# A change to a kernel

A Trainium2 kernel in Tile. Each change is traced through the code before it is run; then its result is given, and at the end why.

## The inputs

From the reference program:

~~~python
D_MODEL = 1024
BATCH = 1
SEQ = 2048
DEPTH = 1
DEC_BATCH = 8
DEC_SEQ = 1
PAST_LEN = 8192
PAGE_SIZE = 128
HEAD_DIM = 64
ATT_HEADS = 8
KV_HEADS = 4
GROUP = ATT_HEADS // KV_HEADS
ATT_WIDTH = ATT_HEADS * HEAD_DIM
KV_WIDTH = KV_HEADS * HEAD_DIM
IDX_HEADS = 8
IDX_DIM = 32
TOPK = 256
POOL_WINDOWS = (2, 4, 8, 16)
N_POOL_GROUPS = 4
POOL_GROUP_DIM = 64
POOL_WIDTH = N_POOL_GROUPS * POOL_GROUP_DIM
POOL_STATE = 15
MEM_HEADS = 4
MEM_WIDTH = MEM_HEADS * HEAD_DIM
N_MEM = 256
MIX_WIDTH = ATT_WIDTH + POOL_WIDTH + MEM_WIDTH
D_FF = 2816
CONV_WIDTH = 3
NUM_BUCKETS = 32
MAX_DISTANCE = 2048
QB = 128
EPS = 1e-6
IN_SIZES = (ATT_WIDTH, KV_WIDTH, KV_WIDTH, IDX_HEADS * IDX_DIM, IDX_DIM, IDX_HEADS, POOL_WIDTH, MEM_WIDTH)
N_IN = sum(IN_SIZES)
kernel_name = 'hymba_dsa_pool_memory_decoder_step'
~~~

The reference program's inputs, by name, type and shape:

~~~text
x_prompt: float32 [1, 2048, 1024]
x_sample: float32 [8, 1, 1024]
mem_prompt: float32 [1, 256, 1024]
cache_k: float32 [1, 640, 128, 4, 64]
cache_v: float32 [1, 640, 128, 4, 64]
cache_idx_k: float32 [1, 640, 128, 32]
cache_mem_k: float32 [1, 8, 256, 4, 64]
cache_mem_v: float32 [1, 8, 256, 4, 64]
state_pool: float32 [1, 8, 15, 256]
state_conv: float32 [1, 8, 2, 5632]
page_table: int32 [8, 64]
rel_bias: float32 [32, 8]
norm1_g: float32 [1, 1024]
w_in: float32 [1, 1024, 1832]
q_norm_g: float32 [1, 64]
k_norm_g: float32 [1, 64]
mem_norm_g: float32 [1, 1024]
w_mem_kv: float32 [1, 1024, 512]
mq_norm_g: float32 [1, 64]
mk_norm_g: float32 [1, 64]
w_pool: float32 [1, 4, 64, 64]
pool_scale: float32 [1, 256]
w_out: float32 [1, 1024, 1024]
norm2_g: float32 [1, 1024]
w_up: float32 [1, 1024, 5632]
conv_w: float32 [1, 3, 5632]
conv_b: float32 [1, 5632]
w_down: float32 [1, 2816, 1024]
~~~

## The kernel

This version passes the check below. Parts that the changes do not touch are left out, as marked.

~~~python
import math
from contextlib import ExitStack, contextmanager
import numpy as np
import concourse.bass as bass
import concourse.tile as tile
from concourse import mybir
from concourse._compat import with_exitstack
F32 = mybir.dt.float32
F32R = mybir.dt.float32r
BF = mybir.dt.bfloat16
I32 = mybir.dt.int32
U32 = mybir.dt.uint32
AF = mybir.ActivationFunctionType
OP = mybir.AluOpType
AX = mybir.AxisListType
PSUM = bass.MemoryType.PSUM
DRAM = bass.MemoryType.DRAM
# ... lines 18 to 21 left out
TQ = 128
S = 2048
NB = S // TQ
D = 1024
KC = D // 128
NS = 8
HD = 64
FF = 2816
NF = FF // 128
TABW = 2176
MAGIC = float(0x5F3759DF)
TGT = 252.5
ITERS = 7
# ... lines 35 to 41 stand in the diff
CUT = 8
BY_DVE = 13
MEM_AT = (3, 7, 11, 15)
BY_V, BY_S = (2, 3, 4, 5, 6, 7, 8, 12), (9, 10, 11, 13, 14, 15)
COLS = BY_V + BY_S
CTX = {"schedule_with_timeline_sim": True}
def search_consts():
# ... lines 49 to 51 left out
    for j, b in enumerate(COLS):
        for p in range(128):
            n = b * TQ + p + 1
            z = nd.inv_cdf(1.0 - TGT / n)
            lo, hi = z - 0.8, z + 0.8
            o[p, :, j] = z, lo, hi, n * (1.0 - nd.cdf(lo)) - TGT, n * (1.0 - nd.cdf(hi)) - TGT
# ... lines 58 to 68 left out
def tile_decoder(ctx, tc, I, O, C):
    nc = tc.nc
    (y_p, y_s, k_p, v_p, ik_p, pool_p, conv_p, mk_p, mv_p, k_s, v_s, ik_s, pool_s, conv_s) = O
    dma = nc.sync.dma_start
    @contextmanager
    def later(n):
        tc.cur_priority += n
        yield
        tc.cur_priority -= n
    def pool(name, bufs=1, side="left", stack=ctx, **kw):
        if kw.get("space") != DRAM:
            kw["reuse_waits"] = "tile"
        return stack.enter_context(tc.tile_pool(name=name, bufs=bufs, side=side, **kw))
    cst = pool("cst")
    dram = pool("dram", space=DRAM)
    small = pool("small", bufs=4)
    ident = cst.tile([128, 128], F32, name="ident")
    nc.vector.memset(ident, 1.0)
    nc.gpsimd.affine_select(ident, ident, pattern=[[1, 128]], compare_op=OP.is_equal, fill=0.0,
# ... lines 88 to 91 left out
    for r in range(2):
        nc.vector.tensor_copy(two[64 * r:64 * r + 64], ident[64 * r:64 * r + 64, 64 * r:64 * r + 64])
# ... lines 94 to 100 left out
    with tc.tile_pool(name="vps", bufs=1, side="right", space=PSUM) as vps, tc.tile_pool(name="vsb", bufs=1) as vsb:
        n1 = vsb.tile([KC, 128], F32, name="n1")
        dma(n1, I["norm1_g"][0].rearrange("(n c) -> n c", c=128))
# ... lines 104 to 121 left out
    g1 = lambda k: vcol[:, k:k + 1]
# ... lines 123 to 128 left out
    def bcast_rows(dst, src, n, p=128):
        dma(dst, bass.AP(tensor=src.tensor, offset=src.offset, ap=[[0, p], [1, n]]))
# ... lines 131 to 148 left out
    sS_d = dram.tile([128, 4, 129], F32, name="sS_d")
# ... lines 150 to 162 left out
        v.tensor_scalar(x, ss, scale, EPS, op0=OP.mult, op1=OP.add)
        v.tensor_scalar(y.bitcast(I32), x.bitcast(I32), -0.5, MAGIC, op0=OP.mult, op1=OP.add)
        for _ in range(3):
# ... lines 166 to 175 left out
        v.tensor_scalar(x, ss, scale, EPS, op0=OP.mult, op1=OP.add)
        v.tensor_scalar(y.bitcast(I32), x.bitcast(I32), -0.5, MAGIC, op0=OP.mult, op1=OP.add)
        for _ in range(3):
# ... lines 179 to 183 left out
    def split_psum(ps, hi, lo):
        nc.scalar.activation(hi, ps, AF.Copy)
        nc.vector.tensor_tensor(lo, ps, hi.bitcast(F32), op=OP.subtract)
    def split_w(raw, hi, lo, g):
        nc.scalar.activation(hi, raw, AF.Copy, scale=g)
        nc.vector.scalar_tensor_tensor(lo, raw, g, hi.bitcast(F32), op0=OP.mult, op1=OP.subtract)
    def split_g(raw, hi, lo, g):
        nc.gpsimd.tensor_tensor(hi, raw, g.to_broadcast(raw.shape), op=OP.mult)
        nc.vector.scalar_tensor_tensor(lo, raw, g, hi.bitcast(F32), op0=OP.mult, op1=OP.subtract)
# ... lines 193 to 274 left out
    def scores(b, iqst, iws):
        N = (b + 1) * TQ
        ng = (N + 1023) // 1024
        G = N // ng
# ... lines 279 to 281 left out
        for h in range(8):
            for g in range(ng):
                ps = isps.tile([128, 1024], F32, name="isc")
                o = 512 - w if np_ == 2 else 0
                for i in range(np_):
                    nc.tensor.matmul(ps[:, o + i * w:o + i * w + w], iqst[h // 4][:, h % 4, :],
                                     ikst[:, g * G + i * w:g * G + i * w + w], start=True, stop=True)
                rl = defp.tile([128, 1024], F32, name="rl", bufs=4)
                nc.scalar.activation(rl[:, :G], ps[:, o:o + G], AF.Relu, scale=32 ** -0.5)
                d = sc[b][:, g * G:g * G + G]
                if h == 0:
                    nc.vector.tensor_scalar(d, rl[:, :G], iws[:, 0:1], None, op0=OP.mult)
                else:
                    nc.vector.scalar_tensor_tensor(d, rl[:, :G], iws[:, h:h + 1], d, op0=OP.mult, op1=OP.add,
                                                   accum_out=ssum[:, g, cj:cj + 1] if h == 7 else None)
        nc.scalar.activation(junkA[:, :N], sc[b], AF.Square, accum_out=ssq[:, cj:cj + 1])
        dg = sc[b][:, N - TQ:N]
        nc.gpsimd.affine_select(dg, dg, pattern=[[-1, 128]], compare_op=OP.is_ge, fill=-FMAX / 2,
                                base=0, channel_multiplier=1)
    def sample_scores(z, sp2, ap2, aps):
        V = nc.vector
        pti = sp2.tile([128, 4], I32, name="pti", bufs=1)
        pt_ = I["page_table"]
        dma(pti, bass.AP(tensor=pt_.tensor, offset=pt_.offset, ap=[[1, 128], [128, 4]]))
        ptf = sp2.tile([128, 4], F32, name="ptf", bufs=1)
        nc.gpsimd.tensor_copy(ptf, pti)
        gidx = sp2.tile([128, 4, 4], I32, name="gidx", bufs=1)
        for q in range(4):
            nc.gpsimd.tensor_scalar(gidx[:, :, q], ptf, 4.0, float(q), op0=OP.mult, op1=OP.add)
        wB = sp2.tile([128, 4, 8], F32, name="wB", bufs=1)
        for b in range(NS):
            src = s_B_d[b:b + 1, 32:40]
            dma(wB[64 * (b % 2):64 * (b % 2) + 64, b // 2, :],
                bass.AP(tensor=src.tensor, offset=src.offset, ap=[[0, 64], [1, 8]]))
# ... lines 316 to 318 left out
        for half in range(2):
            iqd = ap2.tile([128, 4, 4, 32], F32, name="iqd")
            src = z[:NS, 128 * half:128 * half + 128].rearrange("p (h o d) -> p h o d", o=1, d=32)
            nc.gpsimd.tensor_copy(iqd[:NS], src.to_broadcast([NS, 4, 4, 32]))
            pt = aps.tile([128, 4, 128], F32, name="tp")
            for j in range(4):
                nc.tensor.transpose(pt[:, j, :NS], iqd[:NS, j], ident[:NS, :NS])
# ... lines 326 to 328 left out
        sS = sp2.tile([128, 4, 129], F32, name="sS", bufs=1)
        nc.gpsimd.memset(sS[:, :, 128:129], -FMAX)
# ... lines 331 to 336 left out
        V.tensor_reduce(sn, iq8, axis=AX.X, op=OP.add)
        V.tensor_scalar(sn, sn, 32 ** -0.5, 0.0, op0=OP.mult, op1=OP.max)
        V.scalar_tensor_tensor(sn, sn, 8 ** -0.5, B8[:, 32:40], op0=OP.mult, op1=OP.mult)
        sn1 = sp2.tile([NS, 1], F32, name="sn1", bufs=1)
        V.tensor_reduce(sn1, sn, axis=AX.X, op=OP.add)
        dma(snew_d, sn1)
        for e in range(2):
# ... lines 344 to 359 stand in the diff
                pd = aps.tile([128, 8, 2, 32], F32, name="tp")
                for j in range(8):
                    nc.tensor.matmul(pd[:, j], gt[j // 4][:, j % 4, :], qd[:, 2 * c:2 * c + 2].rearrange("p b k h -> p (b k h)"),
                                     start=True, stop=True)
                dots = sp2.tile([128, 32, 8], F32, name="dots")
                for e in range(2):
                    r = slice(64 * e, 64 * e + 64)
# ... lines 367 to 373 stand in the diff
        aps = pool("aps", bufs=2, stack=st, space=PSUM)
        NA = 808
        HA = NA // 2
        wrec = ap_.tile([128, 2, 16], F32, name="wrec")
# ... lines 378 to 380 left out
        for g, w in enumerate((2, 4, 8, 16)):
# ... lines 382 to 386 left out
        def windows(u, n, name):
# ... lines 388 to 390 left out
            G = nc.gpsimd.tensor_tensor
            G(a[:, :, 1:w], u[:, :, 1:w], u[:, :, 0:w - 1], op=OP.add)
            G(c[:, :, 3:w], a[:, :, 3:w], a[:, :, 1:w - 2], op=OP.add)
            nc.gpsimd.tensor_copy(a[64:128, 0, 15:w], c[64:128, 0, 15:w])
            G(a[:, 1, 7:w], c[:, 1, 7:w], c[:, 1, 3:w - 4], op=OP.add)
            G(c[:, 1, 15:w], a[:, 1, 15:w], a[:, 1, 7:w - 8], op=OP.add)
            nc.gpsimd.tensor_copy(a[64:128, 1, 15:w], c[64:128, 1, 15:w])
            return a[:, :, 15:w]
        def pool_map(u, n, first, name, put):
# ... lines 400 to 406 left out
            nc.gpsimd.tensor_tensor(z, z, u[:, :, 15:15 + n], op=OP.subtract)
            def finish():
                for c in range(2):
                    pp = aps.tile([128, 512], F32, name="tp")
# ... lines 411 to 413 left out
        def load(b):
            sq = small.tile([128, 1], F32, name="xsq")
            p, xh, xl = load_x_T(b, ap2, aps, sq)
            r = rsqrt(sq[:p], p, 1, 1.0 / D)
            nc.vector.tensor_copy(rst[:p, b:b + 1], r)
            return p, xh, xl
        ahead = load(NB)
        wAh = ap_.tile([128, KC, NA], F32R, name="wAh")
        wAl = ap_.tile([128, KC, NA], F32R, name="wAl")
        for c in range(0, NA, HA):
            for k in range(KC):
                i = (c > 0) * KC + k
                raw = first[:, i * HA:i * HA + HA]
                wk = w_in[k * 128:k * 128 + 128]
                if c == 0:
                    dma(raw, wk[:, 1024:1024 + HA])
                else:
                    dma(raw[:, 0:552 - HA], wk[:, 1024 + HA:1576])
                    dma(raw[:, 552 - HA:], wk[:, 768:1024])
# ... lines 433 to 439 stand in the diff
                    sc[i] = scp.tile([128, (i + 1) * TQ], F32, name=f"sc{i}")
            p, xh, xl = ahead
            rs = rst[:p, b:b + 1]
            pA = aps.tile([128, HA], F32, name="pj")
            pB = aps.tile([128, HA], F32, name="pj")
            outs = [(pA, lambda k: wAh[:, k, 0:HA], lambda k: wAl[:, k, 0:HA]),
                    (pB, lambda k: wAh[:, k, HA:], lambda k: wAl[:, k, HA:])]
            z = ap2.tile([128, NA], F32, name="zA")
# ... lines 448 to 452 left out
            if b != NB - 1:
                ahead = load((b + 1) % (NB + 1))
            nc.scalar.activation(z[:p, 0:HA], pA[:p], AF.Copy, scale=rs)
            nc.scalar.activation(z[:p, HA:], pB[:p], AF.Copy, scale=rs)
            if b == NB:
                dma(s_iq_d, z[:p, 0:256])
# ... lines 459 to 466 stand in the diff
            dma(v_p[0, 0, q0:q0 + TQ].rearrange("t h d -> t (h d)"), z[:, 552:808])
            if b == NB - 1:
                dma(pool_p[0, 0], z[113:128, 296:552])
            pt = aps.tile([128, 2, 128], F32, name="tp")
            for j in range(2):
                nc.tensor.transpose(pt[:, j, :], z[:, 296 + 128 * j:424 + 128 * j], ident)
            if b % 2 == 0:
                old, uT = uT, ap2.tile([128, 2, 15 + 256], F32, name="uT")
# ... lines 475 to 478 left out
            c0 = 15 + 128 * (b % 2)
            nc.scalar.activation(uT[:, :, c0:c0 + 128], pt, AF.Copy)
            if b % 2 == 1:
                t0 = q0 - 128
                def put(c, ps, t0=t0):
                    o = ap2.tile([128, 256], F32, name="po")
                    nc.scalar.activation(o, ps, AF.Copy, scale=psc(c))
# ... lines 486 to 489 left out
            ikd = ap2.tile([128, 4, 32], F32, name="ikd")
            nc.gpsimd.tensor_copy(ikd, z[:, None, 256:288].to_broadcast([128, 4, 32]))
            pt = aps.tile([128, 2, 128], F32, name="tp")
            nc.tensor.transpose(pt[:, 0, :], ikd, ident)
            ik = ikst[:, q0:q0 + TQ]
            nc.scalar.activation(ik, pt[:, 0, :], AF.Copy, scale=his)
# ... lines 496 to 501 left out
            for half in range(2):
                iqd = ap2.tile([128, 4, 4, 32], F32, name="iqd")
                src = z[:, 128 * half:128 * half + 128].rearrange("p (h o d) -> p h o d", o=1, d=32)
                nc.gpsimd.tensor_copy(iqd, src.to_broadcast([128, 4, 4, 32]))
                pt = aps.tile([128, 4, 128], F32, name="tp")
                for j in range(4):
                    nc.tensor.transpose(pt[:, j, :], iqd[:, j], ident)
                if b < LATE:
                    dst = ap2.tile([128, 4, 128], F32R, name="iqst", bufs=3)
                else:
                    dst = defp.tile([128, 4, 128], F32R, name=f"iqst{b}{half}")
                iqst.append(dst)
                nc.scalar.activation(dst, pt, AF.Copy)
                nc.vector.tensor_tensor(dst[64:128], pt[64:128], dst[64:128].bitcast(F32), op=OP.subtract)
            if b < LATE:
                with later(PA):
# ... lines 518 to 523 stand in the diff
        sc[b] = scl.tile([128, (b + 1) * TQ], F32, name=f"sc{b}")
    for b in late:
        with later(PL):
            scores(b, *late[b])
# ... lines 528 to 534 left out
    def choose(tps):
        blocks = COLS
        n, nd = len(blocks), len(BY_V)
        T = lambda nm, dt=F32, k=None: tp_.tile([128, n] if k is None else [128, k, n], dt, name=nm)
        rn, hn = T("rn"), T("hn")
        for i, b in enumerate(blocks):
# ... lines 541 to 547 left out
        V.tensor_tensor(var, var, a, op=OP.subtract)
        V.tensor_scalar(var, var, 1e-20, None, op0=OP.max)
        V.tensor_scalar(sd.bitcast(I32), var.bitcast(I32), -0.5, MAGIC, op0=OP.mult, op1=OP.add)
        for _ in range(2):
# ... lines 552 to 555 left out
        cur, lo, hi, df = T("cur", k=2), T("lo", k=2), T("hi", k=2), T("df", k=2)
        for t, z in ((cur, 0), (lo, 1), (hi, 2)):
# ... lines 558 to 560 left out
        V.tensor_copy(hi[:, 1], srch[:, 4])
# ... lines 562 to 565 left out
        for it in range(ITERS):
            V.tensor_scalar(nT[:, nd:], th[:, nd:], -1.0, None, op0=OP.mult)
            for i, b in enumerate(blocks):
                N = (b + 1) * TQ
                if i < nd:
                    V.tensor_scalar(junkD[:, :N], sc[b], th[:, i:i + 1], 0.0, op0=OP.is_ge, op1=OP.add,
                                    accum_out=cnt[:, i:i + 1])
                else:
                    nc.scalar.activation(junkA[:, :N], sc[b], AF.Sign, bias=nT[:, i:i + 1], accum_out=cnt[:, i:i + 1])
# ... lines 575 to 584 left out
            V.tensor_tensor(hi[:, 1], hi[:, 1], pg, op=OP.mult)
# ... lines 586 to 603 left out
        V.tensor_reduce(good, a, axis=AX.X, op=OP.min)
# ... lines 605 to 610 left out
        with tc.If(rv < 128):
# ... lines 612 to 629 left out
            for i, b in enumerate(blocks):
                N = (b + 1) * TQ
# ... lines 632 to 649 left out
        for b in sorted(blocks):
            i = blocks.index(b)
            N = (b + 1) * TQ
# ... lines 653 to 673 left out
    with ExitStack() as st:
# ... lines 675 to 692 left out
        for c in range(2):
            for k in range(KC):
                if c and k < 4:
                    if k == 0:
                        more = mp.tile([128, 2, KC, 128], F32, name="mxT").rearrange("p m k t -> p (m k t)")
                    raw = more[:, 512 * k:512 * k + 512]
                else:
                    raw = bxr.tile([128, 512], F32, name="wraw", bufs=2)
# ... lines 701 to 707 left out
        def mem_kv(b):
# ... lines 709 to 737 left out
            for m in range(2):
# ... lines 739 to 748 left out
                G = nc.gpsimd.tensor_tensor
# ... lines 750 to 755 left out
                for j in range(2):
                    dst = mkst.rearrange("p (a b) n -> p a b n", b=2)[:, :, j, 128 * m:128 * m + 128]
# ... lines 758 to 820 left out
        def tables():
# ... lines 822 to 826 left out
            for c0 in range(0, TABW, 512):
# ... lines 828 to 839 left out
                nc.scalar.activation(bsbt[:, c0 // 128:c0 // 128 + nc_], p[:, :nc_, 0:8], AF.Copy)
            dma(btab_d.rearrange("(c p) h -> p c h", p=128), bsbt)
            crow = mtp.tile([128, 1152], F32, name="mt")[:NF * 2, :512].rearrange("p (j c) -> p j c", j=4)
            for j in range(3):
                dma(crow[:, j, :], I["conv_w"][0, j].rearrange("(f c) -> f c", c=128))
            dma(crow[:, 3, :], I["conv_b"][0].rearrange("(f c) -> f c", c=128))
            pc = bpt.tile([128, 4, 128], F32, name="tp")
            for j in range(4):
                nc.tensor.transpose(pc[:, j, :NF * 2], crow[:, j, :], ident[0:NF * 2, 0:NF * 2])
            nc.scalar.activation(convc, pc[:, :, :NF * 2], AF.Copy)
# ... lines 850 to 857 left out
        next(chosen)
        next(chosen)
# ... lines 860 to 869 left out
    def bias(g, cuts=(0, S), R=None):
        R = R or [rp[(2 * g + j) % 3].tile([128, S], F32, name="R") for j in range(2)]
        for a, e in zip(cuts, cuts[1:]):
            for j in range(2):
                t = tab_d[2 * g + j:2 * g + j + 1, :]
                dma(R[j][:, a:e], bass.AP(tensor=t.tensor, offset=t.offset + a, ap=[[1, 128], [1, e - a]]))
        return R
    R0 = bias(0, (0, 512))
    with ExitStack() as st:
        kp2 = pool("kp2", bufs=5, stack=st)
        def values(b):
            q0, v = b * TQ, (vst0 if b < NB // 2 else vst1)[:, b % (NB // 2):b % (NB // 2) + 2]
            hi, lo = v[:, :, :, 0:64], v[:, :, :, 64:128]
            vr = kp2.tile([128, 2, 4, HD], F32, name="kr")
            dma(vr, v_p[0, 0, q0:q0 + 256].rearrange("(c p) h d -> p c h d", p=128))
            nc.scalar.activation(hi, vr, AF.Copy)
            nc.gpsimd.tensor_tensor(lo, vr, hi.bitcast(F32), op=OP.subtract)
        for b in range(0, NB, 2):
# ... lines 888 to 893 left out
            for c in range(2):
                for j in range(2):
                    nc.tensor.transpose(pt[:, j, c, :], kr[:, c, 128 * j:128 * j + 128], ident)
            for j in range(2):
                dst = kst.rearrange("p (a b) n -> p a b n", b=2)[:, :, j, q0:q0 + 256]
                src = pt[64 * j:64 * j + 64].rearrange("p a c t -> p a (c t)")
                split_psum(src, dst[0:64], dst[64:128])
        for b in range(NB // 2, NB, 2):
            values(b)
    rp.append(pool("rp2", stack=kvst))
    next(chosen, None)
    scst.close()
    with spst as st:
        wq = pool("wq", bufs=1, side="right", stack=st)
        wp = pool("wp", bufs=2, side="right", stack=st)
        def divide(y, x, sm):
            for j in range(2):
                nc.tensor.matmul(y[:, j, :], x[:, j, :], two, start=True, stop=True)
            o = wq.tile([128, 2, HD], F32, name="yn", bufs=2)
            nc.vector.tensor_tensor(o, y, sm[:, :, None].to_broadcast([128, 2, HD]), op=OP.mult)
            return o
        def load_q(hi, lo, a, q0):
            qs = []
            for nm, src in (("qa", hi), ("qb", lo)):
                q = wp.tile([128, 2, 256], F32R, name=nm)
                for r in range(2):
                    dma(q[64 * r:64 * r + 64].bitcast(F32), src[a, :, q0:q0 + 256].rearrange("(j p) t -> p j t", j=2))
                qs.append(q)
            return qs
        def parts(pt):
# ... lines 924 to 926 left out
            split_psum(pt, ph[:, :kk], pl[:, :kk])
            return ph, pl
        def mem_attend(b2, a):
# ... lines 930 to 932 left out
            sums = []
            for i in range(2):
                sm = small.tile([128, 2], F32, name="msm")
                s4 = ps_tile("as", [128, 512]).rearrange("p (j n) -> p j n", j=2)
                for j in range(2):
                    h = 2 * a + j
                    nc.tensor.matmul(s4[:, j, :], qa[:, j, i * 128:i * 128 + 128], mkst[:, h, :], start=True, stop=False)
                    nc.tensor.matmul(s4[:, j, :], qb[:, j, i * 128:i * 128 + 128], mkst[:, h, :], start=False, stop=True)
                mx = small.tile([128, 2], F32, name="mmx")
                nc.vector.tensor_reduce(mx, s4, axis=AX.X, op=OP.max, negate=True)
                for j in range(2):
                    nc.scalar.activation(e[:, i, j, :], s4[:, j, :], AF.Exp, bias=mx[:, j:j + 1], accum_out=sm[:, j:j + 1])
                nc.vector.reciprocal(sm, sm)
                sums.append(sm)
            px = ps_tile("ax", [128, 4, 128]).rearrange("p (j i) t -> p j (i t)", j=2)
            for j in range(2):
                h = 2 * a + j
                pt = ps_tile("apt", [128, 2, 256])
                for i in range(2):
                    for c in range(2):
                        nc.tensor.transpose(pt[:, c, i * 128:i * 128 + 128], e[:, i, j, c * 128:c * 128 + 128], ident)
# ... lines 954 to 958 left out
            nc.scalar.activation(x, px, AF.Copy)
            po = ps_tile("ax", [128, 4, 128])
            for i in range(2):
                y = divide(po[:, 2 + i, :].rearrange("p (j d) -> p j d", j=2), x[:, :, 128 * i:128 * i + 128], sums[i])
                nc.tensor.transpose(po[:, i, :], y, ident)
            o = wq.tile([128, 256], F32, name="ao")
            nc.scalar.activation(o, po[:, 0:2, :], AF.Copy)
            dma(mix_d[6 + a, :, q0:q0 + 256], o)
        units = iter([(b2, a) for b2 in range(NB // 2) for a in range(2)])
        def backward(t):
            (ps, pn), (_, n) = t.ap
            return bass.AP(tensor=t.tensor, offset=t.offset + n - 1, ap=[[ps, pn], [-1, n]])
        for _ in range(AHEAD):
            mem_attend(*next(units))
        for g in range(4):
            R = bias(g) if g else bias(0, (512, 1024, S), R0)
            for b in (BLOCKS if g else range(NB)):
                q0 = b * TQ
                if b % 2 == 0:
                    qa, qb = load_q(qh_d, ql_d, g, q0)
                qc = slice((b % 2) * 128, (b % 2) * 128 + 128)
                N = (b + 1) * TQ
                ng = (N + 511) // 512
                cuts = [N * i // ng // 2 * 2 for i in range(ng + 1)]
                pn = []
                sm = small.tile([128, 2], F32, name="asm")
                for j in range(2):
                    if j == 0 or 2 * N > S:
                        whole = wp.tile([128, S], F32, name="t", bufs=TB)
                    t = whole if 2 * N > S else whole[:, j * S // 2:j * S // 2 + N]
                    nc.gpsimd.tensor_tensor(t[:, :N], backward(R[j][:, :N]), nsel[b], op=OP.add)
# ... lines 990 to 999 left out
                    nc.vector.tensor_reduce(m, mx[:, :ng], axis=AX.X, op=OP.max, negate=True)
                    nc.scalar.activation(t[:, :N], t[:, :N], AF.Exp, bias=m, accum_out=sm[:, j:j + 1])
                    pn.append(t)
                nc.vector.reciprocal(sm, sm)
                pa = ps_tile("ax", [128, 4, 128])
                px = pa[:, 0:2, :]
                pxf = px.rearrange("p j t -> p (j t)")
                for k in range(0, b + 1, 2):
                    kk = min(2, b + 1 - k)
                    pt = ps_tile("apt", [128, 2, 256])
                    for c in range(kk):
                        for j in range(2):
                            nc.tensor.transpose(pt[:, c, j * 128:j * 128 + 128], pn[j][:, (k + c) * 128:(k + c) * 128 + 128], ident)
# ... lines 1013 to 1017 left out
                nc.scalar.activation(x, px, AF.Copy)
                y = divide(pa[:, 2, :].rearrange("p (j d) -> p j d", j=2), x, sm)
                nc.tensor.transpose(pa[:, 3, :], y, ident)
                o = wq.tile([128, 256], F32, name="ao")[:, 0:128]
                nc.scalar.activation(o, pa[:, 3, :], AF.Copy)
                dma(mix_d[g, :, q0:q0 + TQ], o)
                u = next(units, None) if b in MEM_AT else None
                if u:
                    mem_attend(*u)
    kvst.close()
    chunks = [(0, 344), (688, 344), (1376, 340)]
    NH = 344
    ffst = ExitStack()
    TN = ("b11", "t1", "t2", "b21", "t3", "b22", "t4")
    tl, th = pool("tl", stack=ffst), pool("th", side="right", stack=ffst)
    tq_ = {}
    for i, nm in enumerate(TN):
        for part in "hl":
            tq_[nm + part] = (tl if len(tq_) >= 9 else th).tile([128, 4, NH], F32R, name=nm + part)
    def operands(ci, stage):
        t0, n = chunks[ci]
        G = nc.gpsimd.tensor_tensor
        for kk in range(0, 4, 2):
            h = lambda nm: tq_[nm + "h"][:, kk:kk + 2, :n]
            l = lambda nm: tq_[nm + "l"][:, kk:kk + 2, :n]
            raw = lambda nm: l(nm).bitcast(F32)
            get = lambda dst, kh, half: dma(dst, h_d[4 * kh + kk:4 * kh + kk + 2, :, t0 + half * n:t0 + half * n + n]
                                            .rearrange("k p t -> p k t"))
            x, y = (stage()[:, 0:2 * n].rearrange("p (k t) -> p k t", k=2) for _ in range(2))
            get(raw("b11"), 0, 0)
            get(x, 0, 1)
            get(raw("b22"), 1, 1)
            get(raw("b21"), 1, 0)
            G(y, x, raw("b11"), op=OP.subtract)
            split_psum(raw("b11"), h("b11"), l("b11"))
            split_psum(y, h("t1"), l("t1"))
            G(x, raw("b22"), x, op=OP.subtract)
            G(y, raw("b22"), y, op=OP.subtract)
            split_psum(y, h("t2"), l("t2"))
            G(y, raw("b21"), y, op=OP.subtract)
            split_psum(raw("b21"), h("b21"), l("b21"))
            split_psum(x, h("t3"), l("t3"))
            split_psum(raw("b22"), h("b22"), l("b22"))
            split_psum(y, h("t4"), l("t4"))
    def second_norm(x1, p, hn, ops, put, nm="oph"):
        sq = small.tile([128, 1], F32, name="osq")
        nc.scalar.activation(hn[:p], x1[:p], AF.Square, accum_out=sq[:p])
        r = rsqrt(sq[:p], p, 1, 1.0 / D)
        nc.scalar.activation(hn[:p], x1[:p], AF.Copy, scale=r)
        for half in range(2):
            ph = ops.tile([128, 4, 128], F32, name=nm)
            for i in range(4):
                k = half * 4 + i
                nc.tensor.transpose(ph[:, i, :p], hn[:p, k * 128:k * 128 + 128], ident[:p, :p])
            put(half, ph)
    with ExitStack() as st:
        ox = pool("ox", stack=st)
        ox.tile([128, D], F32, name="x1")
# ... lines 1076 to 1088 left out
        tst = pool("tst", bufs=3, side="right", stack=st)
        opa, opb = (pool(nm, stack=st, space=PSUM) for nm in ("opa", "opb"))
        ops = pool("ops", bufs=2, stack=st, space=PSUM)
        load = lambda i: (ox2 if i % 3 == 2 else ld0).tile([128, D], F32, name="ld", bufs=1 if i % 3 == 2 else 2)
        woh, wol = [], []
        for k in range(KC):
            raw = load(k)
            dma(raw, I["w_out"][0, k * 128:k * 128 + 128])
# ... lines 1097 to 1099 left out
            split_psum(raw, woh[k], wol[k])
        order = [4, 5, 2, 3, 0, 1, 6, 7, 14, 15, 12, 13, 10, 11, 8, 9]
        for i, b in enumerate(order):
# ... lines 1103 to 1107 left out
            split_psum(mt, mh, ml)
            xt = load(i)
# ... lines 1110 to 1119 left out
            x1 = ox.tile([128, D], F32, name="x1")
            nc.vector.tensor_tensor(x1, py, xt, op=OP.add)
# ... lines 1122 to 1138 left out
    with ExitStack() as st:
# ... lines 1140 to 1145 left out
        dma(pti, bass.AP(tensor=pt_.tensor, offset=pt_.offset, ap=[[1, 128], [128, 4]]))
        ptf = sp.tile([128, 4], F32, name="ptf")
        V.tensor_copy(ptf, pti)
        sS = sp.tile([128, 4, 129], F32, name="sS")
        dma(sS, sS_d)
        s2 = ExitStack()
# ... lines 1152 to 1162 left out
        def total(thr, op):
            V.tensor_tensor(ge, sS, thr[:, :, None].to_broadcast([128, 4, 129]), op=op)
            V.tensor_reduce(cn, ge, axis=AX.X, op=OP.add)
            p = sps.tile([128, 512], F32, name="sb")
            nc.tensor.matmul(p[:, 0:4], bones, cn, start=True, stop=True)
            return p[:, 0:4]
        V.memset(cand, 0)
        V.tensor_scalar(kp, total(cand.bitcast(F32), OP.is_ge), 255.5, None, op0=OP.is_lt)
# ... lines 1171 to 1173 left out
        V.tensor_scalar(kp, total(cand.bitcast(F32), OP.is_ge), 255.5, None, op0=OP.is_gt)
# ... lines 1175 to 1239 left out
        for u in range(2):
            for b in range(NS):
                cr = ss_.tile([128, 132], F32, name="cr", bufs=4)
                nc.gpsimd.indirect_dma_start(out=cr, out_offset=None, in_=crow_d[:, :],
                                             in_offset=bass.IndirectOffsetOnAxis(ap=ci_[:, u, b:b + 1].bitcast(U32), axis=0))
# ... lines 1245 to 1259 left out
        s3 = ExitStack()
        sp2 = pool("sat", bufs=2, side="right", stack=s3)
# ... lines 1262 to 1267 left out
        for b in range(NS):
            qb = sp3.tile([128, 4, 2, HD], F32, name="sqb", bufs=3)
            src = s_q_d[b:b + 1, :]
# ... lines 1271 to 1281 left out
        for b in range(NS):
            qb = sp3.tile([128, 4, HD], F32, name="smqb")
            src = s_mq_d[b:b + 1, :]
# ... lines 1285 to 1297 left out
        dma(k64, bass.AP(tensor=k_s.tensor, offset=k_s.offset, ap=[[HD, 32], [0, 2], [1, HD]]))
        nf = sp2.tile([64, 1], F32, name="nf", bufs=1)
        dma(nf, bass.AP(tensor=nflag_d.tensor, offset=nflag_d[:, :].offset, ap=[[1, NS], [0, 8], [1, 1]]))
        nbias = sp2.tile([64, 1], F32, name="nbias", bufs=1)
        src = btab_d[127:128, :]
        dma(nbias, bass.AP(tensor=src.tensor, offset=src.offset, ap=[[0, NS], [1, 8], [1, 1]]))
        V.tensor_tensor(q64, q64, k64, op=OP.mult)
        ln = sp2.tile([64, 1], F32, name="ln", bufs=1)
        V.tensor_reduce(ln, q64, axis=AX.X, op=OP.add)
# ... lines 1307 to 1340 left out
        def weigh(ps, b, W, n):
            V.tensor_tensor(W[:, 0], W[:, 0], W[:, 1], op=OP.add)
            hi, lo = (sp3.tile([128, 512], F32R, name=nm, bufs=1)[:, :n] for nm in ("svh", "svl"))
# ... lines 1344 to 1359 left out
        for b in range(NS):
            Vg = sp3.tile([128, 2, 256], F32, name="Vg")
            for u in range(2):
                nc.gpsimd.indirect_dma_start(out=Vg[:, u, :], out_offset=None, in_=vf,
                                             in_offset=bass.IndirectOffsetOnAxis(ap=row[:, u, b:b + 1].bitcast(U32), axis=0))
            W = sp3.tile([128, 2, 512], F32, name="sw", bufs=1)
# ... lines 1366 to 1379 left out
        for b in range(NS):
            Vm = sp3.tile([128, 2, 256], F32, name="Vg")
            dma(Vm, I["cache_mem_v"][0, b].rearrange("(u p) h d -> p u (h d)", p=128))
            W = sp3.tile([128, 2, 512], F32, name="sw", bufs=1)[:, :, 0:256]
# ... lines 1384 to 1395 left out
        s4 = ExitStack()
        sp2 = pool("spp", side="right", stack=s4)
# ... lines 1398 to 1409 left out
        for g, w in enumerate((2, 4, 8, 16)):
            r, c = slice(64 * (g % 2), 64 * (g % 2) + 64), g // 2
            V.tensor_reduce(z[r, c, :], ue[r, c, :, 16 - w:16], axis=AX.X, op=OP.add)
            V.scalar_tensor_tensor(z[r, c, :], z[r, c, :], 1.0 / w, ue[r, c, :, 15], op0=OP.mult, op1=OP.subtract)
# ... lines 1414 to 1417 left out
        dma(pool_s[0, :, 0:14, :], I["state_pool"][0, :, 1:15, :])
        dma(pool_s[0, :, 14, :], s_B_d[:, 40:296])
        s4.close()
        s4 = ExitStack()
        sp2 = pool("spo", bufs=2, side="right", stack=s4)
# ... lines 1423 to 1425 left out
        split_psum(s_mix, smx[:, :, :NS], smx[:, :, 32:40])
        for k in range(KC):
            for c in range(2):
                wo = sp2.tile([128, 512], F32, name="swo", bufs=2)
                dma(wo, I["w_out"][0, k * 128:k * 128 + 128, 512 * c:512 * c + 512])
                wh, wl = (sp2.tile([128, 512], F32R, name=nm, bufs=1) for nm in ("swh", "swl"))
                split_psum(wo, wh, wl)
# ... lines 1433 to 1436 left out
        for c in range(2):
            cs = slice(512 * c, 512 * c + 512)
            fold = sp2.tile([128, 512], F32, name="swo", bufs=2)[:NS]
            nc.scalar.activation(fold, po[c][32:40], AF.Copy)
# ... lines 1441 to 1451 left out
        s4.close()
        with tc.tile_pool(name="sv", bufs=1, side="right") as sv:
            scv = sv.tile([128, NS, 2, 2 * NF], F32, name="scv")
            flat = I["state_conv"][0].rearrange("b j (f c) -> (b j f) c", c=128)
            svf = scv.rearrange("p b j f -> p (b j f)")
            nrow = NS * 2 * 2 * NF
            for r0 in range(0, nrow, 128):
# ... lines 1459 to 1462 left out
                nc.tensor.transpose(pt[:, :n], srow[:n], ident[:n, :n])
# ... lines 1464 to 1470 left out
    tc.cur_priority -= 5500
    act_d = dram.tile([NF, 128, S + NS], F32, name="act_d")
    hal = fp.tile([128, 2, 2, NF], F32, name="hal")
    hal_of = lambda f: hal[:, :, :, f].rearrange("p t j -> p j t")
    ups = fp.tile([128, NS, 2 * NF], F32, name="ups")
    cw = lambda j, c: convc[:, j, c:c + 1]
    with ffst as st:
        fw = pool("fw", bufs=3, stack=st)
        fs = pool("fs", bufs=2, stack=st)
        fq = pool("fq", bufs=8, stack=st)
        fx = pool("fx", stack=st)
        fu = pool("fu", bufs=2, stack=st)
        fc_ = pool("fc", bufs=3, stack=st)
        fd = pool("fd", bufs=2, stack=st)
        DW = 640
        fpa, fpc, fpb = (pool(nm, bufs=2, stack=st, space=PSUM) for nm in ("fpa", "fpc", "fpb"))
        bank = lambda p: p.tile([128, 512], F32, name="py")
        dma(conv_s[0, :, 0, :], I["state_conv"][0, :, 1, :])
        def up(ci):
            t0, N = chunks[ci]
            m = 2 * N
            ns = NS if ci == 2 else 0
            n = m - ns
            for f in range(NF):
                g, v = (fw.tile([128, KC, 128], F32, name="wr") for _ in range(2))
                for j, w in enumerate((g, v)):
                    c0 = j * FF + f * 128
                    dma(w, I["w_up"][0][:, c0:c0 + 128].rearrange("(k p) n -> p k n", p=128))
                g0, g1_, v0, v1 = g[:, 0:4], g[:, 4:8], v[:, 0:4], v[:, 4:8]
                G = nc.gpsimd.tensor_tensor
                def two_parts(w):
                    p = [fq.tile([128, 4, 128], F32R, name=nm) for nm in ("wh", "wl")]
                    split_psum(w, *p)
                    return p
                def product(d, a, nm, first):
                    bh, bl = tq_[nm + "h"], tq_[nm + "l"]
                    ah, al = a
                    kw = dict(skip_group_check=not first)
                    for k in range(4):
                        nc.tensor.matmul(d[:, :N], ah[:, k], bh[:, k, :N], start=first and k == 0, stop=False, **kw)
                        nc.tensor.matmul(d[:, :N], ah[:, k], bl[:, k, :N], start=False, stop=False, **kw)
                        nc.tensor.matmul(d[:, :N], al[:, k], bh[:, k, :N], start=False, stop=k == 3, **kw)
                s, s3 = (fs.tile([128, 4, 128], F32, name="s") for _ in range(2))
                x1, x5, u2 = (fx.tile([128, NH], F32, name=nm)[:, :N] for nm in ("fx1", "fx5", "fu2"))
                u = fu.tile([128, 2, 2 * NH + 2], F32, name="u")
                if ci:
                    nc.gpsimd.tensor_copy(u[:, :, 0:2], hal_of(f))
                else:
                    nc.gpsimd.memset(u[:, :, 0:2], 0.0)
                lo, hi = slice(2, 2 + N), slice(2 + N, 2 + m)
                pa, pc, pb = bank(fpa), bank(fpc), bank(fpb)
                product(pa, two_parts(g0), "b11", True)
                nc.scalar.activation(x1, pa[:, :N], AF.Copy)
                G(s, v0, v1, op=OP.add)
                product(pc, two_parts(s), "t1", True)
                nc.scalar.activation(x5, pc[:, :N], AF.Copy)
                G(s, s, g0, op=OP.subtract)
                product(pa, two_parts(s), "t2", False)
                nc.scalar.activation(u2, pa[:, :N], AF.Copy)
                product(pb, two_parts(g1_), "b21", True)
                nc.vector.tensor_tensor(u[:, 0, lo], pb[:, :N], x1, op=OP.add)
                G(s3, g0, v0, op=OP.subtract)
                product(pa, two_parts(s3), "t3", False)
                nc.vector.tensor_tensor(u[:, 1, hi], pa[:, :N], x5, op=OP.add)
                G(s, g1_, s, op=OP.subtract)
                product(pc, two_parts(s), "b22", False)
                nc.vector.tensor_tensor(u[:, 0, hi], pc[:, :N], u2, op=OP.add)
                product(pa, two_parts(v1), "t4", False)
                nc.scalar.activation(u[:, 1, lo], pa[:, :N], AF.Copy)
                nc.gpsimd.tensor_copy(hal_of(f), u[:, :, n:n + 2])
                ct = []
                for j in range(2):
                    fc = j * NF + f
                    c_ = fc_.tile([128, 2 * NH], F32, name="ct")
                    nc.scalar.activation(c_[:, :n], u[:, j, 2:2 + n], AF.Identity, bias=cw(3, fc), scale=cw(2, fc))
# ... lines 1546 to 1558 left out
        turn = [0]
        def down(t0, nb, rest, c, spare=None, fr=None):
# ... lines 1561 to 1564 left out
            for i in range(nb):
                ys.append(bank((fpa, fpc, fpb)[turn[0] % 3]))
                turn[0] += 1
            if rest:
                yr = bank(spare)
            for f in range(NF):
                dr = fd.tile([128, 512], F32, name="dr", bufs=3)
                dma(dr, I["w_down"][0, f * 128:f * 128 + 128, cs])
                dh = fd.tile([128, 512], F32R, name="dh")
                dl = fd.tile([128, 512], F32R, name="dl")
                split_psum(dr, dh, dl)
                ah = (fr if rest else fd).tile([128, k + 40 if rest else k], F32R, name="ah")
                al = (fr if rest else fd).tile([128, k + rest], F32R, name="al", bufs=3)
                raw = al[:, :k + rest].bitcast(F32)
                dma(raw, act_d[f, :, t0:t0 + k + rest])
                nc.scalar.activation(ah[:, :k + rest], raw, AF.Copy)
                if rest:
                    nc.gpsimd.memset(ah[:, k + rest:k + 32].bitcast(F32), 0.0)
                    nc.vector.tensor_tensor(ah[:, k + 32:k + w], raw[:, k:], ah[:, k:k + rest].bitcast(F32), op=OP.subtract)
                nc.vector.tensor_tensor(al[:, :k], raw[:, :k], ah[:, :k].bitcast(F32), op=OP.subtract)
# ... lines 1585 to 1593 left out
            if rest:
# ... lines 1595 to 1597 left out
                nc.scalar.activation(fold, yr[32:w], AF.Copy)
# ... lines 1599 to 1615 left out
        for q0, q1, w in ((0, 4, 512), (4, 5, 128)):
            pt = bank(fpx)
            for q in range(q0, q1):
                src = ups[:, 2 * q - 2:2 * q, :] if q else hal.rearrange("p t j f -> p (t j f)")
# ... lines 1620 to 1657 left out
~~~

## The check

Each version is built for the chip and then run in the instruction-level simulator with its race detector on. The run must end, and the outputs must be finite and agree with the reference within bounds. A version can fail by a data race, a semaphore race, a deadlock, NaN or inf, wrong values, a read of memory that it has not written, or a refusal by the build. The simulator fills memory that was never written with NaN and refuses most reads of bytes that still belong to an earlier tile. Tile gives a tile its slot at its first write; tiles of one tag take their slots in the order in which the code first writes them, while other ready work may be reordered; a deadlock over slots is found when the kernel is built.

## Change 1, to the kernel above

~~~diff
--- before.py
+++ after.py
@@ -35,7 +35,7 @@
 LATE = 14
 MEM_KV, TAB = 0, 3
 ZB = 3
-PA, PL, SA = 0, 600, 300
+PA, PL, SA = 0, 600, 100
 AHEAD = 2
 TB = 5
 BLOCKS = [2 * i + j for i in (3, 7, 2, 6, 1, 5, 0, 4) for j in range(2)]
@@ -344,16 +344,21 @@
             dma(sS[64 * e + 63:64 * e + 64, :, 128:129],
                 snew_d.rearrange("(c e) o -> e c o", e=2)[e:e + 1])
         ckv = I["cache_idx_k"][0].rearrange("n (q k) d -> (n q) (k d)", q=4)
+        def gather(i):
+            G = sp2.tile([128, 1024], F32, name="G")
+            nc.gpsimd.indirect_dma_start(out=G, out_offset=None, in_=ckv,
+                                         in_offset=bass.IndirectOffsetOnAxis(ap=gidx[:, i // 4, i % 4:i % 4 + 1].bitcast(U32), axis=0))
+            return G
+        G = gather(0)
+        yield
         for c in range(4):
             for q in range(4):
-                G = sp2.tile([128, 1024], F32, name="G")
-                nc.gpsimd.indirect_dma_start(out=G, out_offset=None, in_=ckv,
-                                             in_offset=bass.IndirectOffsetOnAxis(ap=gidx[:, c, q:q + 1].bitcast(U32), axis=0))
+                G, ahead = (gather(4 * c + q + 1) if 4 * c + q < 15 else None), G
                 gt = []
                 for u in range(2):
                     pt = aps.tile([128, 4, 128], F32, name="tp")
                     for j in range(4):
-                        nc.tensor.transpose(pt[:, j, :], G[:, 512 * u + 128 * j:512 * u + 128 * j + 128], ident)
+                        nc.tensor.transpose(pt[:, j, :], ahead[:, 512 * u + 128 * j:512 * u + 128 * j + 128], ident)
                     t = sp2.tile([128, 4, 128], F32, name="gt")
                     nc.scalar.activation(t, pt, AF.Copy)
                     gt.append(t)
@@ -367,7 +372,9 @@
                     nc.scalar.activation(dots[r].rearrange("p (j k) h -> p j (k h)", k=4), pd[r, :, e], AF.Relu, scale=32 ** -0.5)
                 nc.gpsimd.tensor_tensor(dots, dots, wB[:, c:c + 1, :].to_broadcast([128, 32, 8]), op=OP.mult)
                 V.tensor_reduce(sS[:, c, 32 * q:32 * q + 32], dots, axis=AX.X, op=OP.add)
-        dma(sS_d, sS)
+                if 4 * c + q == 15:
+                    dma(sS_d, sS)
+                yield
     with ExitStack() as st:
         ap_ = pool("ap_", stack=st)
         ap2 = pool("ap2", bufs=2, stack=st)
@@ -433,7 +440,7 @@
                 split_w(raw, wAh[:, k, c:c + HA], wAl[:, k, c:c + HA], g1(k))
         sst = ExitStack()
         for b in [NB] + list(range(NB)):
-            if b == 0:
+            if b == 8:
                 sst.close()
                 scp = pool("scp", side="right", stack=scst)
                 for i in range(11, LATE):
@@ -459,8 +466,8 @@
                 dma(s_B_d, z[:p, 256:552])
                 dma(ik_s.rearrange("l b t d -> (l b t) d"), z[:p, 256:288])
                 dma(v_s.rearrange("l b t h d -> (l b t) (h d)"), z[:p, 552:808])
-                with later(SA):
-                    sample_scores(z, pool("six", bufs=2, side="right", stack=sst), ap2, aps)
+                units = sample_scores(z, pool("six", bufs=2, side="right", stack=sst), ap2, aps)
+                next(units)
                 continue
             q0 = b * TQ
             dma(ik_p[0, 0, q0:q0 + TQ], z[:, 256:288])
@@ -518,6 +525,10 @@
                     scores(b, iqst, iws)
             else:
                 late[b] = iqst, iws
+            if b < 8:
+                for _ in range(2):
+                    with later(SA):
+                        next(units)
         mapped()
     scl = pool("scl", side="right", stack=scst)
     for b in range(LATE, NB):
~~~

### Trace

1. Hunks in order.
 - `SA` goes from 300 to 100, a priority offset only.
 - `sample_scores` becomes a generator. `gather(i)` writes tag "G" (pool "six", bufs=2) one unit ahead. There is a yield after `gather(0)` and one after each of 16 units. `dma(sS_d, sS)` moves inside unit 15.
 - `sst.close()` and the opening of `scp` move from `b == 0` to `b == 8`.
 - The call becomes `units = sample_scores(...)` plus one `next(units)`.
 - At the foot of the block loop, `if b < 8` runs `next(units)` twice.

2. `SA` and `later`. `later` adds 100 to `tc.cur_priority` around each `next(units)` and takes it off again. The first `next` runs with no offset. Priorities order ready work and carry no dependency, so this closes here.

3. Gather indices. The removed index was `gidx[:, c, q:q + 1]`. The new one is `gidx[:, i // 4, i % 4:i % 4 + 1]` with i = 4c+q.
 - First unit: c=0, q=0 uses G(0) and issues gather(1), which is [0, 1].
 - Middle unit: c=1, q=3 uses G(7) and issues gather(8), which is [2, 0].
 - Last unit: c=3, q=3 has 15 < 15 false, so no gather is issued and G(15) is used.
 In `G, ahead = (gather(...)), G` the right side is evaluated first, so `ahead` is the older tile. The transposes read `ahead`. Inside the generator `ahead` is local and does not disturb the loop's own `ahead = load(...)`. Indices are right.

4. Slots of "G". Is there a cycle with two slots? gather(0) takes one and gather(1) the other. gather(2), at the start of unit 1, needs G(0) free. The last readers of G(0) are unit 0's eight transposes, traced earlier, and they wait on nothing from gather(2). The same holds at every trip, so two slots suffice.

5. Tags shared with the main loop. Each unit takes two "tp" tiles for `pt` and one for `pd`, from `aps` with bufs=2. `pd` is 8·2·32 = 512 fp32, one 2 KiB bank, within the Trainium skill's one-bank limit for a matmul output on the PSUM page. Each `pt` is copied to `gt` by ScalarE before the next is needed, and `pd` is read by the Relu activations of the same unit. No "tp" tile is held across a yield. The "gt" pair lives inside one unit as well. Program order is itself a feasible order for these slots.

6. Tiles that live across yields. Could `z` ("zA", bufs=2 in `ap2`) be rotated away while the generator still needs it? The printed reads of `z` are the two `src = z[:NS, ...]` lines, before the first yield. The resumed code reads `wB`, `sS`, `gidx`, `qd`, `ident` and `ckv`. `wB`, `sS` and `gidx` are bufs=1 tiles of "six". The allocation of `qd` is left out. No printed line shows one of these being overwritten.

7. Pool order on the right side. "six" is opened at `b == NB` and now stays open through blocks 0 to 7. `scp` opens only after `sst.close()`. The two therefore still replace one another and never add up. `scp` holds sc[11], sc[12] and sc[13], and their first writer is `scores(11)`, after block 8. Opening it later is early enough.

8. How many units run? The generator needs 1 + 16 `next` calls to pass `if 4 * c + q == 15: dma(sS_d, sS)`. The foot supplies 2 per block, so all eight blocks 0..7 must reach the foot: 8·2 = 16. If any of them leaves the body early, the count falls short and `sst.close()` at b=8 abandons the rest without an error. Question: do blocks 0 and 1 reach the foot?

9. Blocks 0 and 1 against `scores`. `COLS = BY_V + BY_S` holds 2..15 and neither 0 nor 1. `scores` writes `ssum[:, g, cj:cj + 1]` and `ssq[:, cj:cj + 1]` unconditionally, with one column per searched block. `search_consts` loops only over `COLS`, and `choose` sizes its tiles by `len(blocks)`. Blocks 0 and 1 have at most 256 keys and TOPK is 256, so they have no threshold to search for and no column.

10. Yet the foot reads `if b < LATE: with later(PA): scores(b, iqst, iws)`, with no guard on b >= 2 at that place. The `for half in range(2)` block above sits at loop-body indentation too. If 0 and 1 are to stay out of `scores`, the body must leave them earlier, by a `continue` before the `iqst` work. Lines 496 to 501, just after the index-key copy that every block needs, are left out, as are 279 to 281 where `cj` is set. The statement itself is therefore not visible. What is visible is that a block without a column cannot sensibly execute the printed `scores` body.

11. Consequence if blocks 0 and 1 leave early. `next(units)` then runs only for b = 2..7, which is 12 calls. Units 0..11 execute, so c = 0, 1, 2 are finished. Unit 11 also issues gather(12), whose tile nobody reads. Units 12..15 are never traced, `sS[:, 3, 0:128]` is never reduced into, and `dma(sS_d, sS)` is never issued. At b=8 the pool closes. Later `dma(sS, sS_d)` in the sample phase reads a DRAM tile with no writer. Before the change the store stood unconditionally at the end of `sample_scores`, so it did not depend on which blocks reach the foot.

12. Remaining places. `units` is rebound later by `units = iter([...])` in the attention phase, after the last `next` of the generator, so the names do not collide. The generator is left suspended at its last yield even in a full run, which is harmless because no statement follows that yield. The moved `dma(sS_d, sS)` is a plain SBUF-to-DRAM copy of [128, 4, 129], and in a full run it follows the final `tensor_reduce` in trace order.

13. Weighing. Slots, indices, pool order and tile lifetimes hold. The one weak place is the unit count, which has no margin: 16 needed and 16 supplied only if blocks 0 and 1 reach the foot. `COLS` starting at 2, with `scores` unguarded at the foot, points to those blocks being skipped. The skip line is not printed, so doubt remains. The forecast is that the `sS_d` store is lost and its later load reads memory never written.

Verdict before the run: it reads memory that it has not written, or goes out of bounds (chance of passing: 32 in 100).

### Result

The version produced NaN or inf.

~~~text
NonfiniteError: sS_d_126 has 66048 nan elements, 100%
~~~

## Trying a fix

Step 11 found it: `sS_d_126` is `sS_d`, and 66048 = 128·4·129, the whole tile, so unit 15's store never ran. The foot likely made 12 of 16 calls. Draining `units` before `sst.close()` supplies the rest, whichever blocks skip the foot.

~~~diff
--- before.py
+++ after.py
@@ -442,4 +442,7 @@
         for b in [NB] + list(range(NB)):
             if b == 8:
+                with later(SA):
+                    for _ in units:
+                        pass
                 sst.close()
                 scp = pool("scp", side="right", stack=scst)
~~~

The loop resumes the generator until it ends, so every remaining unit and `dma(sS_d, sS)` are traced while pool "six" is still open. No tile is added, and the two slots of "tp", "G" and "gt" rotate as at the foot. The remaining risk is a second fault in the suspended generator, such as a slot conflict around block 8 or the placement of `scp`, which opens afterwards as before. Chance of passing: 87 in 100.

The patched version passed the check.

The pass confirms that units, and with them the store, were left untraced; the patch cures that, though it was not run on a chip. It does not confirm the 12 calls, which rest on a left-out line. The units left over are now traced together at block 8, so part of the spreading is given up. "No tile is added" is false: those units bring their own tiles; only tags and pools are unchanged.

## Why change 1 failed

A Python generator that is not resumed emits nothing and raises no error, so a store placed inside it exists only if enough `next` calls reach it. The rule comes from the code. Before the change, the store stood in straight-line code at the end of `sample_scores` and depended on no later block of the loop. A run on a chip would go wrong too, since the program holds no store to `sS_d` and the selection would work on whatever that DRAM held.

The trace in hindsight. Steps 8 to 11 decided it: the calls fell short and the store was lost.

Step 6 is false in "the two `src = z[:NS, ...]` lines": `sample_scores` prints one such line, run twice by `for half in range(2)`.

Step 10 inferred the early exit of blocks 0 and 1 from `COLS` and the columns of `scores`. The patched version's pass shows that units were missing, but a drain takes any number of them, so it settles neither the count nor which blocks skip the foot. Step 6 also left the allocation of `qd` open; the pass shows nothing wrong there in the simulator.

Step 12's suspended generator no longer occurs: the drain runs it to its end.

To carry over. When straight-line code becomes a generator driven from another loop, count the `next` calls on the iterations that really reach the call, leaving out those that exit early, and check that they reach the final store; where the count is in doubt, drain the generator before its pools close.
